# A change to a kernel

A Trainium2 kernel in raw Bass. Each change is traced through the code before it is run; then its result is given, and at the end why.

## The inputs

From the reference program:

~~~python
D_MODEL = 1024
BATCH = 1
SEQ = 512
DEPTH = 1
EPS = 1e-6
CONV_WIDTH = 4
N_BRANCHES = 3
GMLP_WIDTH = D_MODEL
GMLP_GROUPS = 8
GMLP_GROUP_DIM = GMLP_WIDTH // GMLP_GROUPS
GMLP_CHUNK = 128
LRU_WIDTH = D_MODEL
LRU_HEADS = 8
LRU_HEAD_DIM = LRU_WIDTH // LRU_HEADS
LRU_C = 8.0
SSD_WIDTH = D_MODEL
SSD_HEAD_DIM = 64
SSD_HEADS = SSD_WIDTH // SSD_HEAD_DIM
SSD_GROUPS = 4
SSD_HEADS_PER_GROUP = SSD_HEADS // SSD_GROUPS
SSD_STATE = 128
SSD_CHUNK = 128
SSD_CONV_DIM = SSD_WIDTH + 2 * SSD_GROUPS * SSD_STATE
MLP_HIDDEN = 4 * D_MODEL
GMLP_IN = 2 * GMLP_WIDTH
LRU_IN = 2 * LRU_WIDTH
SSD_IN = SSD_WIDTH + SSD_CONV_DIM + SSD_HEADS
GATE_IN = N_BRANCHES * D_MODEL
D_IN = GMLP_IN + LRU_IN + SSD_IN + GATE_IN
SPLIT_POINTS = (GMLP_IN,
                GMLP_IN + LRU_IN,
                GMLP_IN + LRU_IN + SSD_WIDTH,
                GMLP_IN + LRU_IN + SSD_WIDTH + SSD_CONV_DIM,
                GMLP_IN + LRU_IN + SSD_IN)
DEPTH_2 = 2
MEM_LEN = 256
D_FF = 2816
def setup_inputs(seed=0):
    out = dict(first_inputs(seed))
    for name, value in second_inputs(seed + 1).items():
        if name != "x":
            out[name + "_2"] = value
    return out
def setup_inputs(seed=0):
    import zlib
    import numpy as np
    out = dict(_drawn_inputs(seed))
    spreads = {}
    factors = {'lru_b_r': 5.982,
     'lru_b_i': 3.912,
     'ffn1_norm_2': 5.429,
     'mix_norm_2': 3.491,
     'conf_dw_b_2': 6.214,
     'conf_ln_g_2': 36.245,
     'conf_ln_b_2': 36.623,
     'xa_norm_2': 8.0,
     'mem_norm_2': 8.0,
     'ffn2_norm_2': 8.0,
     'final_norm_2': 32.283}
    for name, (base, spread) in spreads.items():
        noise = np.random.default_rng([zlib.crc32(name.encode()), seed]).standard_normal(out[name].shape)
        drawn = base * np.exp(spread * noise) if base else spread * noise
        out[name] = __import__('jax').numpy.asarray(drawn.astype(out[name].dtype))
    for name, factor in factors.items():
        out[name] = (out[name] * factor).astype(out[name].dtype)
    return out
~~~

## The kernel

This version passes the check below. Parts that the changes do not touch are left out, as marked.

~~~python
from contextlib import ExitStack
import numpy as np
import concourse.bass as bass
from concourse import mybir
P = 128
S = 512
D = 1024
KT = D // P
NB = S // P
MEM = 256
EPS = 1e-6
LN_EPS_2 = 1e-5
# ... lines 13 to 106 left out
class Signal:
    marks = {}
    def __init__(self, sem, name):
        self.sem, self.name, self.n = sem, name, 0
    def mark(self, *key):
        self.n += 1
        Signal.marks[self.name, key] = self.n
        return 1
    def at(self, *key):
        return Signal.marks.get((self.name, key), 1)
# ... lines 117 to 126 left out
def build_program(nc, A, out):
    names = [n for n, _, _ in PHASES]
    last_pair = TOTAL - 1
    with ExitStack() as ctx:
        def sb(name, shape, dt=F32):
            return ctx.enter_context(nc.sbuf_tensor(name, shape, dt))
        def sem(name):
            return ctx.enter_context(nc.semaphore(name))
        def signal(name):
            return Signal(sem(name), name)
        raw = sb("raw", [P, 2, KT, 256])
        w_hi = sb("w_hi", [P, 2, KT, P], F32R)
        w_lo = sb("w_lo", [P, 2, KT, P], F32R)
        xn_hi = sb("xn_hi", [P, KT * S], F32R)
        xn_lo = sb("xn_lo", [P, KT * S], F32R)
        y_hi = sb("y_hi", [P, KT * S], F32R)
# ... lines 143 to 152 stand in the diff
        small = sb("small", [P, 256])
        size = 37 * S + 8
        arena_at = (nc.sbuf_base + 31) // 32 * 32
        arena = sb("arena", [P, size])
        mix_shape = [P, KT // 2, 4, HALF]
# ... lines 158 to 163 stand in the diff
            return temps[:, i * S:i * S + n]
        def at(off, *shape):
            n = int(np.prod(shape))
            assert off + n <= size, (off, shape, size)
            v = arena[:, off:off + n]
            if len(shape) == 1:
                return v
            dims = "abcd"[:len(shape)]
            return v.rearrange(f"p ({' '.join(dims)}) -> p {' '.join(dims)}", **dict(zip(dims[:-1], shape[:-1])))
# ... lines 173 to 184 left out
        s_const, s_par, s_gw, s_gb, s_lw, s_sp, s_mem, s_pos, s_out = (sem("s_" + n) for n in (
            "const_in", "params_in", "gmlp_w_in", "gmlp_rows_in", "lru_w_in", "ssd_params_in", "mem_in",
# ... lines 187 to 192 stand in the diff
        xbc_v, xbc_a = signal("s_xbc_vector"), signal("s_xbc_act")
        ssd_v, ssd_a = signal("s_ssd_vector"), signal("s_ssd_act")
        z_v, z_a = signal("s_z_vector"), signal("s_z_act")
        split_a, split_v = signal("s_split_hi"), signal("s_split_lo")
        trig_v, trig_a = signal("s_angles"), signal("s_sines")
        rope_v = signal("s_rope")
        conv_v, conv_a, conv_p = signal("s_conv_vector"), signal("s_conv_act"), signal("s_conv_pool")
        dsa_v, dsa_a = signal("s_dsa_vector"), signal("s_dsa_act")
        kv_a = signal("s_memory_keys_act")
        xa_v, xa_a = signal("s_cross_vector"), signal("s_cross_act")
        s_dve, s_act = sem("s_vector_chain"), sem("s_act_chain")
        s_row, s_rows_out = [sem(f"s_head_row{i}") for i in range(2)], sem("s_rows_out")
        loads_free = signal("s_loads_free")
        block_p = signal("s_block_product")
        sum_v, op_a, op_v = signal("s_weight_block_sum"), signal("s_weight_block_hi"), signal("s_weight_block_lo")
        seed_a, gone_v = signal("s_bank_seeded"), signal("s_block_evacuated")
        square_a = signal("s_fp32_square")
        mix_v, mix_a, mix_lo_v = signal("s_token_mix"), signal("s_token_mix_hi"), signal("s_token_mix_lo")
        T = S
# ... lines 212 to 278 left out
        def source(name, i):
# ... lines 280 to 310 left out
            if name[0] == "f":
                layer, part = int(name[3]), int(name[4])
# ... lines 313 to 340 left out
        mean_step, square_step, root_step = 20, 23, 25
# ... lines 342 to 347 stand in the diff
        def weights_part(w, n, k):
# ... lines 349 to 361 left out
        adds = {x: a for a, x in enumerate(x for x in products if x[1])}
        first_products, PRODUCTS_EACH = 8, 3
        products_left = products[PRODUCTS_EACH * (26 - first_products):]
        tap_buffers = [tmp(1), stat[:, :], tmp(4), tmp(5)]
# ... lines 366 to 402 left out
        def operand(n, m, nk):
            if m in block_sums:
                at_ = block_sums[m][n % 2] * T
# ... lines 406 to 442 left out
        def ssd_pe(pe, take, turn, panel_of_gb):
# ... lines 444 to 450 left out
            for g in range(4):
# ... lines 452 to 465 left out
                for o in range(2):
                    bank = take(("st", g, o), (ssd_v, ("st", g, o)), rest_in)
# ... lines 468 to 471 left out
                for r in range(4):
                    if r % 2 == 0:
                        bank = take(("y", g, r // 2), (ssd_v, ("y", g, r // 2)), rest_in)
# ... lines 475 to 482 left out
                    if r % 2:
                        if r == 1:
                            pe.wait_ge(ssd_v.sem, ssd_v.at("st", g, 1))
                        carried = take(("carried", g, r // 2), (ssd_v, ("carried", g, r // 2)),
                                       (1,) if (g, r) == (3, 3) else rest_in)
                        for c in range(1, NB):
# ... lines 489 to 495 stand in the diff
                w = (b + 1) * P
                if b == 0:
                    pe.wait_ge(rope_v.sem, rope_v.at("tile", l, "k", hh // 2))
                pair_banks = [take(("s", l, s + x), (dsa_v, ("s", l, s + x)), score_in) for x in range(2)]
                for x in range(2):
                    o = 64 * x
                    pe.matmul(pair_banks[x][:, 0:w], cut(qkv, hh // 2)[o:o + 64, b * P:(b + 1) * P],
                              cut(qkv, 4 + hh // 2)[o:o + 64, 0:w], start=True, stop=True)\
# ... lines 504 to 511 stand in the diff
            obank = None
            for i in range(-3, len(steps)):
# ... lines 514 to 517 left out
                if i == mean_step:
# ... lines 519 to 521 left out
                if i not in kv_pause and i <= 30:
                    half_kv(l, i + 3 if i < kv_pause[0] else i + 1)
                if i >= 0:
                    b, hh = steps[i]
                    if i == len(steps) - 1:
                        part_of_mixed(l, 0, (2, 3))
                    if hh == 0:
                        obank = take(("o", l, b), (dsa_v, ("o", l, b)), out_in[b % 2])
# ... lines 530 to 536 left out
                if 0 <= i + 1 < len(steps):
                    pe.wait_ge(dsa_a.sem, dsa_a.at("exp", l, i + 1))
                    turn(("p", l, i + 1), [att_p(i + 1)[:, t * P:(t + 1) * P] for t in range(steps[i + 1][0] + 1)],
# ... lines 540 to 546 left out
        def cross_pe(pe, l, take, turn, half_query, part_of_output):
# ... lines 548 to 560 left out
            for i in range(-3, len(cross_steps)):
# ... lines 562 to 581 left out
                if 0 <= i + 1 < len(cross_steps):
                    pe.wait_ge(xa_a.sem, xa_a.at("p", l, i + 1))
                    turn(("xp", l, i + 1), [xp[(i + 1) % 2][:, t * P:(t + 1) * P] for t in range(2)],
# ... lines 585 to 590 left out
        def _(pe):
# ... lines 592 to 600 left out
            def take(key, until, among=None):
# ... lines 602 to 608 left out
                    s_, k_ = banks["until"][b]
                    pe.wait_ge(s_.sem, s_.at(*k_))
# ... lines 611 to 616 stand in the diff
                    m = pe.transpose(bank[0:src.shape[1], o * P:o * P + src.shape[0]], src,
                                     ident[0:src.shape[0], 0:src.shape[0]])
                m.then_inc(full.sem, full.mark(*key))
            def panel(k, bank, hi, lo, tiles, n, ready=None):
                m = None
                for kt in tiles:
                    if ready:
                        ready(k, kt)
                    for t, (a, b) in enumerate(((w_hi, hi), (w_hi, lo), (w_lo, hi))):
# ... lines 626 to 630 left out
            def pair(name, i, n, q, first, second, width, ready=None, after=None):
                if not isinstance(n, int) or n >= 2:
                    pe.wait_ge(s_free, n - 1)
                for k, (hi, lo) in enumerate((first, second)):
# ... lines 635 to 645 left out
            def blocks(name):
# ... lines 647 to 670 left out
                for i in range(4):
                    n, every = P0[name] + i, range(nk // 2)
                    take(("blocks", name, i), (gone_v, (name, i, "x")))
                    take(("extra", name, i), (gone_v, (name, i, "q22")))
# ... lines 675 to 698 left out
                    product(i, MIX4, w, every, False)
# ... lines 700 to 705 stand in the diff
            def by_tile(sig, key, panel_=0):
                def ready(k, kt):
                    if k == panel_:
                        pe.wait_ge(sig.sem, sig.at(*key, kt))
# ... lines 710 to 717 left out
            pe.wait_ge(s_const, 16)
            pe.wait_ge(s_par, 16 * len(BATCHES[0]))
            def turn_params(b):
                n = sum(c for _, c in BATCHES[b])
                turn(("par", b), [prow[0:n, b, :]], (turn_v, ("par", b)))
            turn_params(0)
            for j in range(KT):
# ... lines 725 to 727 left out
                turn(("xs", j), [xs[:, t, j * P:(j + 1) * P] for t in range(NB)], (norm_v, ("lo", 0, j)))
            pe.wait_ge(s_wlo, 2)
            for kt in range(KT):
                pe.wait_ge(norm_v.sem, norm_v.at("lo", 0, kt))
                for t, (a, b) in enumerate(((w_hi, n_hi), (w_hi, n_lo), (w_lo, n_hi))):
# ... lines 733 to 782 left out
                     by_tile(gmlp_v, ("lo",), 1) if (name, i) == ("ga", 0) else None,
# ... lines 784 to 805 left out
            def half_kv(l, x):
# ... lines 807 to 842 left out
                        pe.wait_ge(norm_v.sem, norm_v.at("lo", 6 + 5 * l, kt))
# ... lines 844 to 848 left out
            def part_of_mixed(l, k, tiles):
                n = P0[f"mwo{l}"]
                if tiles[0] == 2:
                    pe.wait_ge(s_free, n - 1 + k)
                    pe.wait_ge(s_wlo, 2 * n + k + 1)
                    pe.wait_ge(conv_v.sem, conv_v.at("short_lo", l, 1))
# ... lines 855 to 857 left out
                for kt in tiles:
                    if kt < 2:
                        pe.wait_ge(conv_v.sem, conv_v.at("lo", l, kt))
# ... lines 861 to 865 left out
            def part_of_output(l, k, tiles):
# ... lines 867 to 874 left out
                for kt in tiles:
                    pe.wait_ge(xa_v.sem, xa_v.at("lo", l, kt))
                    for t, (a, b) in enumerate(((w_hi, hi), (w_hi, lo), (w_lo, hi))):
# ... lines 878 to 885 left out
                    pe.wait_ge(lru_v.sem, lru_v.at("lo", KT - 1))
# ... lines 887 to 893 left out
            ssd_pe(pe, take, turn, panel_of_gb)
# ... lines 895 to 902 stand in the diff
            gemm("wo", y, ready=by_tile(split_v, ("merged",)))
            for p in range(4):
                gemm(f"up{p}", xn, ready=None if p else by_tile(norm_v, ("lo", 1)), after=None if p else sums_after_first(1))
# ... lines 906 to 909 left out
            def both_sums(i, k):
# ... lines 911 to 918 stand in the diff
                    for j in range(0, KT, 2):
                        turn(("mem", j), [mem_in[:, t, (j + d) * P:(j + d + 1) * P] for d in range(2) for t in range(2)],
# ... lines 921 to 923 left out
            def out_first_half(i, k):
                if (i, k) == (2, 1):
                    pe.wait_ge(norm_a.sem, norm_a.at("gained", 3))
                    for t in range(NB):
                        turn(("out", t, 0), [cut(h_gained, j)[:, t * P:(t + 1) * P] for j in range(4)], (turn_a, ("out", t, 0)))
            def rotate(l, key, among=None):
                kind_, t = key
                pe.wait_ge(s_free, P0[{"qi": "qidx", "ki": "kidx"}.get(kind_, kind_) + str(l)] + t // 2 + 1)
                bank = take(("rot", l) + key, (rope_v, ("rot", l) + key), among)
                if kind_ == "ki":
                    twice = take(("twice", l), (rope_v, ("tile", l, "ki", 0)))
# ... lines 935 to 937 left out
                    pe.matmul(twice[:, :], twofold[:, 0, :], kw[0:64, :], start=True, stop=True)\
                      .then_inc(full.sem, full.mark("rot", l, *key))
                    return
                pe.matmul(bank[:, :], rot, rope_tile(key), start=True, stop=True)\
                  .then_inc(full.sem, full.mark("rot", l, *key))
# ... lines 943 to 982 left out
            for l in range(2):
                def ffn(f, r):
                    for part in range(3):
                        first, last = (f, l, part) == ("f1", 0, 0), (f, l, part) == ("f2", 1, 2)
                        gemm(f"{f}u{l}{part}", normed_for(f"{f}u{l}{part}"), ready=None if part else by_tile(norm_v, ("lo", 2 if first else r)),
                             after=memory if (f, l, part) == ("f1", 0, 1) else None if part else both_sums if first else sums_after_first(r),
                             unroll=(f, l, part) == ("f1", 0, 1))
                        if part < 2:
                            blocks(f"{f}d{l}{part}")
                            continue
                        gemm(f"{f}d{l}{part}", inner_of(f"{f}d{l}{part}"), ready=y_ready(BASE[f"{f}d{l}{part}"][2], FFN_PARTS[part]),
# ... lines 994 to 1002 left out
                for kt in range(KT):
                    pe.wait_ge(norm_v.sem, norm_v.at("lo", r + 1, kt))
                    for t, (a, b) in enumerate(((key_hi, hi), (key_hi, lo), (key_lo, hi))):
# ... lines 1006 to 1008 left out
                between_panels(l, 0)
# ... lines 1010 to 1016 stand in the diff
                    pair(f"mwo{l}", i, n, n % 2, inner_of(f"mwo{l}"), inner_of(f"mwo{l}"), S)
# ... lines 1018 to 1022 left out
                cross_pe(pe, l, take, turn, half_query, part_of_output)
# ... lines 1024 to 1028 left out
            bank = take(("norm", 14), (norm_v, ("var", 14)))
            pe.wait_ge(norm_v.sem, norm_v.at("summed", 14, KT - 1))
            for t in range(NB):
                m = pe.matmul(bank[:, t:t + 1], stat[:, t * P:(t + 1) * P], ones[:, 0:1], start=True, stop=True)
            m.then_inc(full.sem, full.mark("norm", 14))
            pe.wait_ge(s_free, TOTAL)
            pe.wait_ge(norm_a.sem, norm_a.at("gained", KT - 1))
            for t in range(NB):
                turn(("out", t, 1), [cut(h_gained, 4 + j)[:, t * P:(t + 1) * P] for j in range(4)],
# ... lines 1038 to 1040 left out
        def ssd_act(act, link, after_panel_of_gb):
            for g in range(4):
# ... lines 1043 to 1047 left out
                def exponentials(r):
# ... lines 1049 to 1054 left out
                    part = slice(64 * (r % 2), 64 * (r % 2) + 64)
                    act.activation(head_exp[r // 2][part, :], row_of(g, r)[part, :], ACT.Exp)\
                       .then_inc(ssd_a.sem, ssd_a.mark("row", g, r))
                exponentials(0)
                for r in range(4):
# ... lines 1060 to 1063 left out
                    if r < 3:
                        exponentials(r + 1)
# ... lines 1066 to 1071 stand in the diff
                act.wait_ge(s_free, P0[f"conv{l}"] + 2)
            else:
                src, w, acc = hc[k][:, t:t + S], col("sc_dw_2", (l * 3 + t) * 2 + k), tmp(2 + k)
                act.wait_ge(conv_v.sem, conv_v.at("short_in", l))
# ... lines 1076 to 1082 left out
                    act.wait_ge(conv_p.sem, conv_p.at("add", l, a - 4))
# ... lines 1084 to 1088 left out
        def dsa_act(act, l, prep, product):
# ... lines 1090 to 1103 left out
            def conv_silu(k):
                act.wait_ge(conv_v.sem, conv_v.at("ln", l, k))
                act.activation(cv[k], cv[k], ACT.Silu, scale=col("conf_ln_g_2", 2 * l + k),
                               bias=col("conf_ln_b_2", 2 * l + k)).then_inc(conv_a.sem, conv_a.mark("y", l, k))
            for i in range(-2, len(steps)):
                s, p = i + 2, kv_finished(i)
                if s < len(steps):
                    b, hh = steps[s]
                    w, c = (b + 1) * P, 8 * (b % 2) + hh
# ... lines 1113 to 1118 stand in the diff
                if i == len(steps) - 3:
                    conv_silu(0)
# ... lines 1121 to 1145 left out
                        act.activation(cut(mixed_, 2 + k), tmp(2 + k), ACT.Copy).then_inc(conv_a.sem, conv_a.mark("hi", l, 2 + k))
# ... lines 1147 to 1152 left out
                        act.activation(cut(mixed_, k), cv[k], ACT.Copy).then_inc(conv_a.sem, conv_a.mark("hi", l, k))
# ... lines 1154 to 1194 left out
                           .then_inc(xa_a.sem, xa_a.mark("hi", l, 2 * x + d))
        @block.scalar
        def _(act):
# ... lines 1198 to 1346 left out
            def seed(name, i, which):
# ... lines 1348 to 1353 left out
                dst, value = {"y": (y, x), "z": (z, x), "w": (w, z)}[which]
# ... lines 1355 to 1384 left out
            def root(r, n=S):
                act.wait_ge(norm_v.sem, norm_v.at("var", r))
                act.activation(stat[:, 0:n], stat[:, 0:n], ACT.Sqrt).then_inc(norm_a.sem, norm_a.mark("std", r))
            def norm_tile(r, j, gain=None, g0=0):
                if gain:
                    act.activation(cut(norm_buffers(r)[0], j), cut(h, j), ACT.Copy, scale=col(gain, g0 + j))\
                       .then_inc(norm_a.sem, norm_a.mark("hi", r, j))
                if j >= 3:
                    act.wait_ge(norm_v.sem, norm_v.at("summed", r, j - 2))
                act.activation(tmp(j % 2) if j else stat[:, :], cut(h, j), ACT.Square)\
                   .then_inc(norm_a.sem, norm_a.mark("square", r, j))
            def follow(name, r, gain=None, g0=0, more_of=None):
                def more(i, k, n):
# ... lines 1398 to 1401 left out
                    norm_tile(r, 2 * i + k, gain, g0)
# ... lines 1403 to 1408 stand in the diff
                act.activation(tmp(2 + j % 2) if j else tmp(4), cut(h, j), ACT.Square, scale=col("final_norm_g", j))\
# ... lines 1410 to 1417 left out
                           .then_inc(turn_a.sem, turn_a.mark("out", t, 0))
# ... lines 1419 to 1424 stand in the diff
                act.wait_ge(s_x[t], 16)
# ... lines 1426 to 1439 left out
                   .then_inc(norm_a.sem, norm_a.mark("hi", 0, j))
# ... lines 1441 to 1497 left out
                    act.activation(cut(b_hi, g), tmp(4 + g % 2), ACT.Copy).then_inc(gmlp_a.sem, gmlp_a.mark("hi", g))
# ... lines 1499 to 1542 left out
                act.activation(cut(b_hi, j), cut(lru_y, j), ACT.Copy).then_inc(lru_a.sem, lru_a.mark("hi", j))
# ... lines 1544 to 1553 left out
                    act.wait_ge(lru_v.sem, lru_v.at("lo", KT - 1))
# ... lines 1555 to 1585 left out
            def group_squares(g):
                for k in range(2):
                    if k == 0:
                        act.wait_ge(z_v.sem, z_v.at("gated", 2 * g + 1))
# ... lines 1590 to 1595 stand in the diff
            def group_norm(g):
                for k in range(2):
                    act.wait_ge(z_v.sem, z_v.at("y", 2 * g + k))
                    act.activation(cut(b_hi, 2 * g + k), tmp(4 + k), ACT.Copy).then_inc(z_a.sem, z_a.mark("hi", 2 * g + k))
            for i in range(NPAIR["z"]):
                n = P0["z"] + i
                q = n % 2
                for k in range(2):
# ... lines 1604 to 1606 left out
                        act.wait_ge(s_free, n)
                    if i >= 1:
# ... lines 1609 to 1614 stand in the diff
                    else:
                        ins.then_inc(z_a.sem, z_a.mark("silu", 2 * i))
# ... lines 1617 to 1621 left out
            for i in range(NPAIR["cgate"]):
                n = P0["cgate"] + i
                q = n % 2
                for k in range(2):
# ... lines 1626 to 1629 left out
                    ins = act.activation(cut(c_gate, 2 * i + k), G[2 * q + k][:, :], ACT.Sigmoid,
                                         bias=col("b_gate", 16 + 2 * i + k))
# ... lines 1632 to 1637 stand in the diff
                    if (i, k) == (1, 0):
                        group_norm(3)
# ... lines 1640 to 1664 left out
            for l in range(2):
# ... lines 1666 to 1679 left out
                for p, (name, i, k) in enumerate(mix):
# ... lines 1681 to 1689 left out
                    if name == "conv" and i == 1:
                        act.wait_ge(conv_v.sem, conv_v.at("gate", l, k))
# ... lines 1692 to 1741 left out
        def ssd_dve(dve, link, after_panel_of_gb):
# ... lines 1743 to 1766 left out
            for g in range(4):
# ... lines 1768 to 1779 left out
                dve.tensor_tensor(cb[:, :, :], B[BANK.get(("cb", g), 0)][:, :].rearrange("p (c l) -> p c l", c=NB),
                                  causal[:, None, :].to_broadcast([P, NB, P]), ALU.mult)\
# ... lines 1782 to 1797 left out
                for r in range(1, 4):
# ... lines 1799 to 1801 left out
                    if r == 3:
# ... lines 1803 to 1808 stand in the diff
            dve.scalar_tensor_tensor(x, x, small[:, 184 + 2 * g + k:185 + 2 * g + k], B[BANK.get(("y", g, k), 0)][:, :],
# ... lines 1810 to 1818 left out
        def rope(dve, link, l, key, part):
            x = rope_tile(key)
            dve.wait_ge(full.sem, full.at("rot", l, *key))
            dve.tensor_tensor(part, B[BANK.get(("rot", l) + key, 0)][:, :], sincos_r[:, 1, :], ALU.mult)\
               .then_inc(rope_v.sem, rope_v.mark("rot", l, *key))
            plain = B[BANK.get(("twice", l), 0)][:, :] if key[0] == "ki" else x
            link(dve.tensor_tensor(x, plain, sincos_r[:, 0, :], ALU.mult))
            dve.tensor_tensor(x, x, part, ALU.add).then_inc(rope_v.sem, rope_v.mark("tile", l, *key))
            dve.wait_ge(rope_v.sem, rope_v.at("tile", l, *key))
# ... lines 1828 to 1855 left out
        def dsa_dve(dve, link, l, lo_of, prep_lo):
            mixed_ = inner_of(f"mwo{l}")
            def mean():
                dve.wait_ge(full.sem, full.at("cln", l, 0))
                dve.tensor_scalar(stat[:, :], B[BANK.get(("cln", l, 0), 0)][:, :], 1.0 / 256, None, ALU.mult)\
                   .then_inc(conv_v.sem, conv_v.mark("stat", l, 0))
                dve.wait_ge(conv_v.sem, conv_v.at("stat", l, 0))
# ... lines 1863 to 1866 left out
                dve.tensor_tensor(tmp(4), tmp(4), tmp(5), ALU.add).then_inc(conv_v.sem, conv_v.mark("summand", l, 1))
# ... lines 1868 to 1890 left out
            def out_lo(b):
                dve.wait_ge(split_a.sem, split_a.at("dsa", l, b))
                lo_of(block_of(mixed_[1], b), out_bank(l, b), block_of(mixed_[0], b)).then_inc(split_v.sem, split_v.mark("dsa", l, b))
            def conv_lo():
                for k in range(2):
                    dve.wait_ge(conv_a.sem, conv_a.at("hi", l, k))
                    lo_of(cut(mixed_[1], k), cv[k], cut(mixed_[0], k)).then_inc(conv_v.sem, conv_v.mark("lo", l, k))
            for i in range(-3, len(steps)):
                if i == square_step + 1:
                    dve.wait_ge(full.sem, full.at("cln", l, 1))
                    dve.tensor_scalar(stat[:, :], B[BANK.get(("cln", l, 1), 0)][:, :], 1.0 / 256, LN_EPS_2, ALU.mult, ALU.add)\
                       .then_inc(conv_v.sem, conv_v.mark("stat", l, 1))
# ... lines 1903 to 1916 left out
                if i == short_step + 1:
                    for k in range(2):
                        dve.wait_ge(conv_a.sem, conv_a.at("hi", l, 2 + k))
                        lo_of(cut(mixed_[1], 2 + k), tmp(2 + k), cut(mixed_[0], 2 + k)).then_inc(conv_v.sem, conv_v.mark("short_lo", l, k))
                if i == mean_step - 4:
# ... lines 1922 to 1929 stand in the diff
                if i == root_step + 1:
                    for k in range(2):
                        dve.tensor_tensor(cv[k], cv[k], stat[:, :], ALU.mult).then_inc(conv_v.sem, conv_v.mark("ln", l, k))
            out_tok(NB - 1)
            out_lo(NB - 1)
        def cross_dve(dve, link, l, lo_of, prep_lo, query):
# ... lines 1936 to 1957 left out
                        dve.wait_ge(xa_a.sem, xa_a.at("hi", l, 2 * x + d))
                        lo_of(cut(inner_of(f"xo{l}")[1], 2 * x + d), B[BANK.get(("xo", l, x, d), 0)][:, :],
                              cut(inner_of(f"xo{l}")[0], 2 * x + d))\
                            .then_inc(xa_v.sem, xa_v.mark("lo", l, 2 * x + d))
        @block.vector
        def _(dve):
# ... lines 1964 to 2004 left out
            def lo_of(dst, value, hi):
                return dve.tensor_tensor(dst, value, hi.bitcast(F32), ALU.subtract)
# ... lines 2007 to 2049 left out
            def mix_lo(name, p, kind_, values):
                dve.wait_ge(mix_a.sem, mix_a.at(name, p, kind_))
                lo_of(m_lo[:, p, kind_, :], values[kind_], m_hi[:, p, kind_, :]).then_inc(mix_lo_v.sem, mix_lo_v.mark(name, p, kind_))
# ... lines 2053 to 2136 left out
            def follow(name, scale, r, gain=None, g0=0, more_of=None):
                def body(i, n, q, landed):
                    for k in range(2):
# ... lines 2140 to 2151 left out
                        norm_tile(r, j, gain, g0)
# ... lines 2153 to 2158 stand in the diff
                    hi, lo = norm_buffers(r)
                    dve.scalar_tensor_tensor(cut(lo, j), cut(h, j), col(gain, g0 + j), cut(hi, j).bitcast(F32),
                                             ALU.mult, ALU.subtract).then_inc(norm_v.sem, norm_v.mark("lo", r, j))
                if j:
                    if j > 1:
                        dve.wait_ge(norm_v.sem, norm_v.at("summed", r, j - 1))
                    dve.wait_ge(norm_a.sem, norm_a.at("square", r, j))
                    dve.tensor_tensor(stat[:, :], stat[:, :], tmp(j % 2), ALU.add)\
                       .then_inc(norm_v.sem, norm_v.mark("summed", r, j))
            def norm_var(r, n=S):
                dve.wait_ge(full.sem, full.at("norm", r))
                dve.tensor_scalar(stat[:, 0:n], B[BANK.get(("norm", r), 0)][:, 0:n], 1.0 / D, EPS, ALU.mult, ALU.add)\
                   .then_inc(norm_v.sem, norm_v.mark("var", r))
            def norm_rstd(r, n=S, dst=rstd):
                dve.wait_ge(norm_a.sem, norm_a.at("std", r))
                link(dve.reciprocal(dst[:, 0:n], stat[:, 0:n]))
            def squared_relu(name, r=None):
                def body(i, n, q, landed):
# ... lines 2177 to 2179 left out
                    def low(k):
                        dve.wait_ge(s_yh, 2 * i + (BASE[name][1] + k + 1))
                        lo_of(cut(y_lo, 2 * i + k), tmp(4 + k), cut(y_hi, 2 * i + k)).then_inc(s_yl, 1)
# ... lines 2183 to 2241 left out
                def squares(ins):
# ... lines 2243 to 2245 left out
            def swiglu(name, r=None, more=None):
                def body(i, n, q, landed):
# ... lines 2248 to 2254 left out
                    if last:
# ... lines 2256 to 2275 left out
                        lo_of(cut(inner_of(name)[1], i), odd, cut(inner_of(name)[0], i)).then_inc(s_yl, 1)
# ... lines 2277 to 2300 left out
                    lo_of(cut(inner_of(name)[1], i), tmp(2 + q), cut(inner_of(name)[0], i)).then_inc(s_yl, 1)
# ... lines 2302 to 2320 left out
            def gained_square(j):
                if j:
                    if j > 1:
                        dve.wait_ge(norm_v.sem, norm_v.at("summed", 4, j - 1))
                    dve.wait_ge(norm_a.sem, norm_a.at("square", 4, j))
                    dve.tensor_tensor(tmp(4), tmp(4), tmp(2 + j % 2), ALU.add).then_inc(norm_v.sem, norm_v.mark("summed", 4, j))
            def both_vars():
                dve.wait_ge(full.sem, full.at("norm", 4))
                dve.wait_ge(norm_v.sem, norm_v.at("var", 2))
                link(dve.tensor_scalar(rstd[:, :], stat[:, :], EPS, None, ALU.mult))
                dve.scalar_tensor_tensor(tmp(4), B[BANK.get(("norm", 4), 0)][:, :], 1.0 / D, rstd[:, :], ALU.mult, ALU.add)\
# ... lines 2332 to 2335 left out
            def normed_h(j):
                dve.scalar_tensor_tensor(cut(h, j), cut(h, j), col("final_norm_g", j), stat[:, :], ALU.mult, ALU.mult)\
# ... lines 2338 to 2354 left out
            for t in range(2):
# ... lines 2356 to 2360 left out
                link(dve.bn_aggr(small[:, s0 + 12:s0 + 14], small[:, s0:s0 + 12]))
                ins = dve.scalar_tensor_tensor(x_sums[:, t:t + 1], small[:, s0 + 12:s0 + 13], small[:, s0 + 12:s0 + 13],
                                               small[:, s0 + 13:s0 + 14], ALU.mult, ALU.add)
            link(ins)
            def params_out(b):
                n = sum(c for _, c in BATCHES[b])
                dve.wait_ge(full.sem, full.at("par", b))
                dve.tensor_copy(par[:, b * P:b * P + n], B[BANK.get(("par", b), 0)][:, 0:n])\
# ... lines 2369 to 2384 left out
                dve.wait_ge(norm_a.sem, norm_a.at("hi", 0, j))
                dve.scalar_tensor_tensor(cut(n_lo, j), B[BANK.get(("xs", j), 0)][:, :], col("norm_mix_g", j),
                                         cut(n_hi, j).bitcast(F32), ALU.mult, ALU.subtract)\
                   .then_inc(norm_v.sem, norm_v.mark("lo", 0, j))
# ... lines 2389 to 2441 left out
            def mixed_lo(g):
                dve.wait_ge(gmlp_a.sem, gmlp_a.at("hi", g))
                lo_of(cut(b_lo, g), tmp(4 + g % 2), cut(b_hi, g)).then_inc(gmlp_v.sem, gmlp_v.mark("lo", g))
# ... lines 2445 to 2448 left out
                        dve.wait_ge(gmlp_v.sem, gmlp_v.at("lo", g - 2))
# ... lines 2450 to 2531 left out
            def lru_lo(j):
                dve.wait_ge(lru_a.sem, lru_a.at("hi", j))
                lo_of(cut(b_lo, j), cut(lru_y, j), cut(b_hi, j)).then_inc(lru_v.sem, lru_v.mark("lo", j))
# ... lines 2535 to 2597 left out
            ssd_dve(dve, link, after_panel_of_gb)
            def group_squares(g):
# ... lines 2600 to 2605 stand in the diff
            def group_norm(g):
                for k in range(2):
                    j = 2 * g + k
                    dve.scalar_tensor_tensor(tmp(4 + k), cut(xbc, j), col("ssd_norm_g", j), rstd[:, :], ALU.mult, ALU.mult)\
                       .then_inc(z_v.sem, z_v.mark("y", j))
                for k in range(2):
                    j = 2 * g + k
                    dve.wait_ge(z_a.sem, z_a.at("hi", j))
                    lo_of(cut(b_lo, j), tmp(4 + k), cut(b_hi, j)).then_inc(z_v.sem, z_v.mark("lo", j))
            for i in range(NPAIR["z"]):
                n = P0["z"] + i
                q = n % 2
                for k in range(2):
# ... lines 2619 to 2625 left out
                    dve.tensor_tensor(cut(xbc, 2 * i + k), cut(xbc, 2 * i + k), tmp(2 + k), ALU.mult)\
                       .then_inc(z_v.sem, z_v.mark("gated", 2 * i + k))
# ... lines 2628 to 2642 left out
            for i in range(NPAIR["cmix"]):
                n = P0["cmix"] + i
                q = n % 2
                for k in range(2):
# ... lines 2647 to 2658 left out
                    lo_of(cut(y_lo, j), cut(merged, j), cut(y_hi, j)).then_inc(split_v.sem, split_v.mark("merged", j))
# ... lines 2660 to 2665 left out
            def memory(i):
# ... lines 2667 to 2671 left out
                if i == 2:
# ... lines 2673 to 2676 left out
                    dve.tensor_tensor(stat[:, 0:MEM], mem_squares[:, 0:MEM], mem_squares[:, MEM:2 * MEM], ALU.add)\
                       .then_inc(norm_v.sem, norm_v.mark("summed", 3, KT - 1))
# ... lines 2679 to 2702 left out
            for l in range(2):
# ... lines 2704 to 2721 left out
                ins.then_inc(conv_v.sem, conv_v.mark("pads", l))
                mix = [(name, i, k) for name in MIX for i in range(NPAIR[name + "0"]) for k in range(2)]
                for p, (name, i, k) in enumerate(mix):
# ... lines 2725 to 2728 left out
                    if p == 1:
# ... lines 2730 to 2735 left out
                        dve.reciprocal(rstd[:, :], stat[:, :]).then_inc(rope_v.sem, rope_v.mark("rstd", l))
# ... lines 2737 to 2740 left out
                    if name == "conv":
# ... lines 2742 to 2746 left out
                        if name == "conv" and i == 1:
                            ins.then_inc(conv_v.sem, conv_v.mark("gate", l, k))
# ... lines 2749 to 2755 left out
                    if (name, i, k) == ("conv", 4, 1):
# ... lines 2757 to 2759 left out
                        ins.then_inc(conv_v.sem, conv_v.mark("short_in", l))
# ... lines 2761 to 2802 left out
            dve.wait_ge(full.sem, full.at("norm", 14))
            dve.tensor_scalar(x_sums, B[BANK.get(("norm", 14), 0)][:, 0:NB], 1.0 / D, EPS, ALU.mult, ALU.add)\
# ... lines 2805 to 2817 left out
        def _(pool):
# ... lines 2819 to 2841 left out
            for l in range(2):
                for (kind_, t, k), a in adds.items():
# ... lines 2844 to 2846 left out
                        pool.wait_ge(conv_p.sem, conv_p.at("add", l, adds[kind_, t - 1, k]))
                    for x in range(2):
                        part = slice(x * S // 2, (x + 1) * S // 2)
                        ins = pool.tensor_tensor(acc[:, part], acc[:, part], tap_buffers[a % 4][:, part], ALU.add)
                    ins.then_inc(conv_p.sem, conv_p.mark("add", l, a))
                    if (kind_, t, k) == ("short", 2, 1):
                        for x in range(2):
                            pool.wait_ge(conv_p.sem, conv_p.at("add", l, adds["short", 2, x]))
                            pool.tensor_tensor(tmp(2 + x), tmp(2 + x), bg[x], ALU.mult)\
                                .then_inc(conv_p.sem, conv_p.mark("short", l, x))
def constants():
    i = np.arange(P)
    ident = np.eye(P, dtype=np.float32)
    ones = np.ones((P, P), np.float32)
    causal = (i[None, :] >= i[:, None]).astype(np.float32)
    rot = np.zeros((P, P), np.float32)
    for m in range(P):
        if m % 64 < 32:
            rot[m + 32, m] = -1.0
        else:
            rot[m - 32, m] = 1.0
    qcausal = np.where(i[None, :] <= i[:, None], 0.0, NEG).astype(np.float32)
    freq = np.float32(10000.0) ** (-np.arange(0, 64, 2, dtype=np.float32) / np.float32(64))
    return np.concatenate([ident, ones, causal, rot, qcausal, np.tile(freq, 4)[:, None].astype(np.float32)], axis=1)
NAMES = ["x", "norm_mix_g", "w_in", "b_gate", "gmlp_ln_g", "gmlp_ln_b", "gmlp_w_s", "gmlp_b_s", "lru_conv_w", "lru_conv_b",
         "lru_w_r", "lru_b_r", "lru_w_i", "lru_b_i", "lru_lambda", "ssd_conv_w", "ssd_conv_b", "ssd_dt_bias",
         "ssd_a_log", "ssd_d", "ssd_norm_g", "w_branch_a", "w_branch_b", "w_branch_c", "w_out", "norm_mlp_g",
         "w_mlp_up", "w_mlp_down", "final_norm_g", "mem_2", "positions_2", "ffn1_norm_2", "ffn1_w_gate_2",
# ... lines 2875 to 2877 left out
def kernel(**inputs):
    import concourse.bacc as bacc
    import concourse.bass_utils as bass_utils
    arrays = {f"in_{n}": np.ascontiguousarray(inputs[n]) for n in NAMES}
# ... lines 2882 to 2893 left out
~~~

## The check

Each version is built for the chip and then run in the instruction-level simulator with its race detector on. The run must end, and the outputs must be finite and agree with the reference within bounds. A version can fail by a data race, a semaphore race, a deadlock, NaN or inf, wrong values, a read of memory that it has not written, or a refusal by the build. The simulator fills memory that was never written with NaN and refuses most reads of bytes that still belong to an earlier tile.

## Change 1, to the kernel above

~~~diff
--- before.py
+++ after.py
@@ -143,10 +143,12 @@
         y_lo = sb("y_lo", [P, KT * S], F32R)
         n_hi, n_lo, b_hi, b_lo = y_hi, y_lo, xn_hi, xn_lo
         h = sb("h", [P, KT * S])
+        consts_at = (nc.sbuf_base + 31) // 32 * 32
         consts = sb("consts", [P, 5 * P + 1])
         ident, ones, causal, rot, qcausal = (consts[:, i * P:(i + 1) * P] for i in range(5))
         inv_freq = consts[:, 5 * P:5 * P + 1]
         par = sb("par", [P, 4 * P])
+        temps_at = (nc.sbuf_base + 31) // 32 * 32
         temps = sb("temps", [P, 6 * S])
         stat = sb("stat", [P, S])
         rstd = sb("rstd", [P, S])
@@ -158,6 +160,8 @@
         key_shape = [P, KT, INDEX]
         key_hi = nc.alloc_sbuf_tensor_at("key_hi", key_shape, F32R, offset=arena_at + 14 * S * 4)
         key_lo = nc.alloc_sbuf_tensor_at("key_lo", key_shape, F32R, offset=arena_at + (14 * S + KT * INDEX) * 4)
+        ones_r = nc.alloc_sbuf_tensor_at("ones_r", [P, P], F32R, offset=consts_at + P * 4)
+        temps_r = nc.alloc_sbuf_tensor_at("temps_r", [P, 6 * S], F32R, offset=temps_at)
         m_hi = nc.alloc_sbuf_tensor_at("m_hi", mix_shape, F32R, offset=arena_at + 21 * S * 4)
         m_lo = nc.alloc_sbuf_tensor_at("m_lo", mix_shape, F32R, offset=arena_at + 29 * S * 4)
         def tmp(i, n=S):
@@ -187,6 +191,7 @@
             "pos_in", "out"))
         full = signal("s_bank_full")
         norm_a, norm_v = signal("s_norm_act"), signal("s_norm_vector")
+        sum_hi_a, sum_lo_v = signal("s_summands_hi"), signal("s_summands_lo")
         turn_a, turn_v = signal("s_turned_out_act"), signal("s_turned_out_vector")
         gmlp_v, gmlp_a, gmlp_p = signal("s_gmlp_vector"), signal("s_gmlp_act"), signal("s_gmlp_pool")
         lru_v, lru_a = signal("s_lru_vector"), signal("s_lru_act")
@@ -342,6 +347,9 @@
         short_step = 2
         kv_pause = (19, 20)
         last_selection = {i: n for n, i in enumerate((1, 5, 7, 9, 11, 13, 15, 17, 19), 7)}
+        PARTS_OF_SUM = {"norm": (0, 1), "both": (2, 3), "zsum": (1, 0), "cln": (5, 4)}
+        def parts_of_sum(what):
+            return [temps_r[:, x * S:(x + 1) * S] for x in PARTS_OF_SUM[what]]
         def raw_part(n, k):
             part = raw[:, n % 2, 4 * k:4 * k + 4, :] if n in BY_TOKEN else raw[:, n % 2, :, k * P:(k + 1) * P]
             return part.rearrange("p a b -> p (a b)") if n in BY_TOKEN else part
@@ -489,7 +497,7 @@
                             cs = slice(c * P, (c + 1) * P)
                             m = pe.matmul(carried[:, cs], st[:, c - 1, P * (r // 2):P * (r // 2) + P], ct[:, cs], start=True, stop=True)
                         m.then_inc(full.sem, full.mark("carried", g, r // 2))
-        def dsa_pe(pe, l, take, turn, half_kv, rotate, part_of_mixed):
+        def dsa_pe(pe, l, take, turn, sum_parts, half_kv, rotate, part_of_mixed):
             score_in, turned_in, sums_in, out_in = (2, 3), ((6, 7), (4, 5))[P0[f"xk{l}"] % 2], (0,), ((1,), (0,))
             def scores(s):
                 b, hh = steps[s]
@@ -504,8 +512,8 @@
                       .then_inc(full.sem, full.mark("s", l, s + x))
             def sums(step):
                 bank = take(("cln", l, step), (conv_v, ("stat", l, step)), sums_in)
-                pe.wait_ge(conv_v.sem, conv_v.at("summand", l, step))
-                pe.matmul(bank[:, :], ones, tmp(4), start=True, stop=True).then_inc(full.sem, full.mark("cln", l, step))
+                pe.wait_ge(sum_lo_v.sem, sum_lo_v.at("cln", l, step))
+                sum_parts(bank, "cln").then_inc(full.sem, full.mark("cln", l, step))
             def turn_out(b):
                 pe.wait_ge(dsa_v.sem, dsa_v.at("o", l, b))
                 turn(("ot", l, b), [o_tok[:, t * P:(t + 1) * P] for t in range(4)], (split_v, ("dsa", l, b)), out_in[b % 2])
@@ -611,6 +619,10 @@
                 banks["until"][b] = until
                 BANK[key] = b
                 return B[b]
+            def sum_parts(bank, what):
+                for t, part in enumerate(parts_of_sum(what)):
+                    m = pe.matmul(bank[:, :], ones_r[:, :], part, start=t == 0, stop=t == 1)
+                return m
             def turn(key, blocks, until, among=None):
                 bank, m = take(key, until, among), None
                 for o, src in enumerate(blocks):
@@ -700,6 +712,10 @@
                 pe.wait_ge(gone_v.sem, gone_v.at(name, 3, "y"))
             def norm_pe(r, n=S, among=None):
                 bank = take(("norm", r), (norm_v, ("var", r)), among)
+                if n == S:
+                    pe.wait_ge(sum_lo_v.sem, sum_lo_v.at("norm", r))
+                    sum_parts(bank, "norm").then_inc(full.sem, full.mark("norm", r))
+                    return
                 pe.wait_ge(norm_v.sem, norm_v.at("summed", r, KT - 1))
                 pe.matmul(bank[:, 0:n], ones, stat[:, 0:n], start=True, stop=True)\
                   .then_inc(full.sem, full.mark("norm", r))
@@ -895,8 +911,8 @@
             wide(False)
             def group_sums(g):
                 bank = take(("zsum", g), (z_v, ("var", g)))
-                pe.wait_ge(z_v.sem, z_v.at("squares", g))
-                pe.matmul(bank[:, :], ones, tmp(0), start=True, stop=True).then_inc(full.sem, full.mark("zsum", g))
+                pe.wait_ge(sum_lo_v.sem, sum_lo_v.at("zsum", g))
+                sum_parts(bank, "zsum").then_inc(full.sem, full.mark("zsum", g))
             gemm("z", normed, unroll=True, after=lambda i, k: group_sums(i - 1) if i and k else None)
             gemm("cgate", normed, unroll=True, after=lambda i, k: group_sums(3) if (i, k) == (0, 1) else None)
             gemm("cmix", branch, unroll=True, ready=by_tile(z_v, ("lo",)))
@@ -911,8 +927,8 @@
                 if (i, k) == (0, 0):
                     norm_pe(2)
                     bank = take(("norm", 4), (norm_v, ("var", 4)))
-                    pe.wait_ge(norm_v.sem, norm_v.at("summed", 4, KT - 1))
-                    pe.matmul(bank[:, :], ones, tmp(4), start=True, stop=True).then_inc(full.sem, full.mark("norm", 4))
+                    pe.wait_ge(sum_lo_v.sem, sum_lo_v.at("both", 4))
+                    sum_parts(bank, "both").then_inc(full.sem, full.mark("norm", 4))
             def memory(i, k):
                 if (i, k) == (0, 0):
                     pe.wait_ge(s_mem, 16)
@@ -1010,7 +1026,7 @@
                 for name in MIX[1:-1]:
                     gemm(f"{name}{l}", normed_for(f"{name}{l}"), unroll=True, after=between(name))
                 values(l)
-                dsa_pe(pe, l, take, turn, half_kv, rotate, part_of_mixed)
+                dsa_pe(pe, l, take, turn, sum_parts, half_kv, rotate, part_of_mixed)
                 wide(False)
                 for i in range(1, 4):
                     n = P0[f"mwo{l}"] + i
@@ -1066,6 +1082,8 @@
                     if r and 4 * g + r > 1:
                         after_panel_of_gb(4 * g + r - 1)
                 after_panel_of_gb(4 * g + 3)
+        def sum_hi(act, what, value, *key):
+            act.activation(parts_of_sum(what)[0], value, ACT.Copy).then_inc(sum_hi_a.sem, sum_hi_a.mark(what, *key))
         def tap_product(act, l, kind_, t, k):
             if kind_ == "conf":
                 src, w, acc = av[k][:, t:t + S], col("conf_dw_2", (l * CONV_TAPS + t) * 2 + k), cv[k]
@@ -1113,6 +1131,10 @@
                     act.wait_ge(dsa_v.sem, dsa_v.at("s", l, s))
                     act.activation(att_p(s)[:, 0:w], att_p(s)[:, 0:w], ACT.Exp, scale=-1.0, bias=small[:, s % 4:s % 4 + 1],
                                    accum_out=p_sums[:, c:c + 1]).then_inc(dsa_a.sem, dsa_a.mark("exp", l, s))
+                for at_, step in ((mean_step - 3, 0), (mean_step + 2, 1)):
+                    if i == at_:
+                        act.wait_ge(conv_v.sem, conv_v.at("summand", l, step))
+                        sum_hi(act, "cln", tmp(4), l, step)
                 if i == root_step:
                     act.wait_ge(conv_v.sem, conv_v.at("stat", l, 1))
                     act.activation(stat[:, :], stat[:, :], ACT.Sqrt).then_inc(conv_a.sem, conv_a.mark("std", l))
@@ -1403,6 +1425,12 @@
                     if more_of:
                         more_of(2 * i + k)
                 only_prep(name, more)
+                if r < 14:
+                    act.wait_ge(norm_v.sem, norm_v.at("summed", r, KT - 1))
+                    sum_hi(act, "norm", stat[:, :], r)
+                if r == 2:
+                    act.wait_ge(norm_v.sem, norm_v.at("summed", 4, KT - 1))
+                    sum_hi(act, "both", tmp(4), 4)
             def gained_square(j):
                 if j >= 3:
                     act.wait_ge(norm_v.sem, norm_v.at("summed", 4, j - 2))
@@ -1419,6 +1447,8 @@
             load_x(act, 2)
             load_x(act, 3)
             act.dma_start(consts[:, :], A["consts"]).then_inc(s_const, 16)
+            act.wait_ge(s_const, 16)
+            act.activation(ones_r[:, :], ones, ACT.Copy).then_inc(sum_hi_a.sem, sum_hi_a.mark("ones"))
             act.wait_ge(norm_v.sem, norm_v.at("one"))
             act.activation(small[:, 228:229], small[:, 229:230], ACT.Sqrt)
             for t in (2, 3):
@@ -1590,6 +1620,9 @@
                     if g >= 1:
                         act.wait_ge(full.sem, full.at("zsum", g - 1))
                     act.activation(tmp(k), cut(xbc, 2 * g + k), ACT.Square).then_inc(z_a.sem, z_a.mark("square", g, k))
+            def group_hi(g):
+                act.wait_ge(z_v.sem, z_v.at("squares", g))
+                sum_hi(act, "zsum", tmp(0), g)
             def group_root(g):
                 act.wait_ge(z_v.sem, z_v.at("var", g))
                 act.activation(stat[:, :], stat[:, :], ACT.Sqrt).then_inc(z_a.sem, z_a.mark("std", g))
@@ -1609,6 +1642,8 @@
                         act.wait_ge(z_v.sem, z_v.at("gated", 2 * i - 2 + k))
                     elif k == 0:
                         act.wait_ge(ssd_v.sem, ssd_v.at("out", 3, 1))
+                    if i and k == 0:
+                        group_hi(i - 1)
                     ins = act.activation(tmp(2 + k), G[2 * q + k][:, :], ACT.Silu)
                     if k == 1:
                         ins.then_inc(s_free, 1)
@@ -1632,6 +1667,7 @@
                     if k == 1:
                         ins.then_inc(s_free, 1)
                     if (i, k) == (0, 0):
+                        group_hi(3)
                         group_norm(2)
                     if (i, k) == (0, 1):
                         group_root(3)
@@ -1803,6 +1839,10 @@
                         skip(dve, g, 0)
                 after_panel_of_gb(4 * g + 3)
                 skip(dve, g, 1)
+        def sum_lo(dve, lo_of, what, value, *key):
+            hi, lo = parts_of_sum(what)
+            dve.wait_ge(sum_hi_a.sem, sum_hi_a.at(what, *key))
+            lo_of(lo, value, hi).then_inc(sum_lo_v.sem, sum_lo_v.mark(what, *key))
         def skip(dve, g, k):
             dve.wait_ge(full.sem, full.at("y", g, 2 * k + 1))
             x, e = cut(xbc, 2 * g + k), head_exp[k]
@@ -1922,8 +1962,12 @@
                     for k in range(2):
                         dve.wait_ge(conv_p.sem, conv_p.at("add", l, adds["conf", CONV_TAPS - 1, k]))
                     dve.tensor_tensor(tmp(4), cv[0], cv[1], ALU.add).then_inc(conv_v.sem, conv_v.mark("summand", l, 0))
+                if i == mean_step - 2:
+                    sum_lo(dve, lo_of, "cln", tmp(4), l, 0)
                 if i == mean_step + 1:
                     mean()
+                if i == mean_step + 2:
+                    sum_lo(dve, lo_of, "cln", tmp(4), l, 1)
                 if i == root_step:
                     dve.wait_ge(conv_a.sem, conv_a.at("std", l))
                     link(dve.reciprocal(stat[:, :], stat[:, :]))
@@ -2153,6 +2197,10 @@
                         if more_of:
                             more_of(j)
                 loop_pairs(dve, name, body, unroll=True)
+                if r < 14:
+                    sum_lo(dve, lo_of, "norm", stat[:, :], r)
+                if r == 2:
+                    sum_lo(dve, lo_of, "both", tmp(4), 4)
             def norm_tile(r, j, gain=None, g0=0):
                 if gain:
                     dve.wait_ge(norm_a.sem, norm_a.at("hi", r, j))
@@ -2600,6 +2648,7 @@
                 for k in range(2):
                     dve.wait_ge(z_a.sem, z_a.at("square", g, k))
                 dve.tensor_tensor(tmp(0), tmp(0), tmp(1), ALU.add).then_inc(z_v.sem, z_v.mark("squares", g))
+                sum_lo(dve, lo_of, "zsum", tmp(0), g)
             def group_rstd(g):
                 dve.wait_ge(full.sem, full.at("zsum", g))
                 scale_by(0, 1.0 / 256, B[BANK.get(("zsum", g), 0)], EPS, z_v, ("var", g), z_a, ("std", g))
~~~

### Trace

1. Hunks in order.
 - Addresses `consts_at` and `temps_at`, taken before `consts` and `temps`.
 - `ones_r` (F32R, over columns P to 2P of `consts`) and `temps_r` (F32R, over all of `temps`).
 - Signals `s_summands_hi`, `s_summands_lo`.
 - `PARTS_OF_SUM`, hi/lo slots of `temps`: norm 0/1, both 2/3, zsum 1/0, cln 5/4.
 - PE: `sum_parts` makes two F32R matmuls into one bank; used in `sums`, `norm_pe` when `n == S`, `group_sums`, `both_sums`.
 - ACT: `sum_hi` in the attention loop at steps 17 and 22, at the end of `follow`, in `group_hi`; a rounding copy of `ones` at the start.
 - DVE: `sum_lo` in the attention loop at 18 and 22, at the end of `follow`, in `group_squares`.

2. Addresses. `ones` is columns 128 to 255, byte offset 512; `ones_r` has `offset=consts_at + P * 4` = 512. `temps` has six slots of 512 floats; `temps_r` has the same size, and part x starts at `x * S`, as `tmp(x)` does. The base is rounded by the expression that `arena_at` uses, just before the allocation. No memory is added beyond the aliases.

3. Operands. Stationary [128,128] and moving [128,512], both F32R in SBUF; output 512 fp32, one bank, which meets the Trainium skill's PSUM rule of one bank per matmul. `start=t == 0, stop=t == 1`: first clears, second accumulates. Both operands are written under F32R names: ACT Copy for hi and `ones_r`, DVE subtract for lo. `lo_of` bitcasts `hi` to F32; `parts_of_sum` returns F32R slices, so that works. The last matmul carries the increment, and matmuls complete in order per the TensorE page.

4. `ones_r` written in place. ACT waits `s_const, 16`, so the DMA has landed. Does that wait block its own producer? The `dma_start` precedes it on the queue and its data come from DRAM, so no. Is the PE's first read after the write? PE waits `sum_lo_v`; DVE marked that after `sum_hi_a.at(what, ...)`, which is at least 2 because `mark("ones")` is 1, and the semaphore counts ACT completions. The write therefore precedes. Value 1.0 rounds to itself, so plain readers of `ones` such as norm 14 keep their value. An early plain reader of `ones` on PE, if there is one in left-out lines, cannot be checked; the write comes before the ACT work for norm 0, whose `("lo", 0, kt)` PE waits for before its first projection.

5. `follow`, norm. `norm_tile` squares into `tmp(j % 2)` for j ≥ 1; j = 6 uses `tmp(0)`, j = 7 `tmp(1)`. ACT then waits `("summed", r, 7)`, by which DVE has consumed both (summed 7 waits on summed 6). `sum_hi` writes `tmp(0)` from `stat`. DVE `sum_lo` waits `sum_hi_a`, which came after summed 7 completed, so the read-after-write on `stat` within DVE is covered by a semaphore too. It writes `tmp(1)`. PE waits `("norm", r)` on `sum_lo_v`.
 Is there a cycle? ACT reaches the wait after its own square 7; DVE summed 7 needs only that square and h. DVE then waits on ACT's next instruction. No PE work lies in between beyond what square 7 already needed. Closed.

6. When is `tmp(0)` or `tmp(1)` overwritten next? Before the change PE read only `stat`. `norm_var` waits `full.at("norm", r)` on DVE, and ACT's `root` waits `var`, so anything after these is ordered. The bodies of `swiglu`, `squared_relu` and the mix stage before `norm_var` are left out; the printed pieces use `tmp(2 + q)` and `tmp(4 + k)`, not slots 0 and 1. Not decided further.

7. r = 2, both. `gained_square` accumulates in `tmp(4)` with squares in `tmp(2 + j % 2)`. ACT waits `("summed", 4, 7)` and writes `tmp(2)`; j = 6 used slot 2 and j = 7 slot 3, both consumed. DVE writes `tmp(3)` after `("both", 4)`. DVE issues `more_of(7)` inside the loop before `sum_lo`, so ACT's wait is met even though DVE's norm `sum_lo` stands between: ACT does norm hi first, then both hi, the same order as DVE.
 Can `swiglu` write `tmp(2)` before the norm-4 matmuls have read it? Norm 4 follows norm 2 on PE. `both_vars` uses `rstd` as scratch (`rstd = stat * EPS`) while `stat` holds the variance, so it belongs before the square root and `norm_rstd(2)`; it waits `full.at("norm", 4)`. Evacuations that need the reciprocal come after that. Closed on that reading.

8. zsum. ACT squares into `tmp(0)`, `tmp(1)`; DVE adds into `tmp(0)` and marks `squares`; ACT `group_hi(g)` waits that and writes `tmp(1)`, which DVE has finished reading. DVE then computes `tmp(0) - tmp(1)` in place, same addresses element by element. PE reads after `sum_lo`. The next squares on ACT wait `full.at("zsum", g - 1)`, raised now by the second matmul, so both slots are protected.

9. Deadlock in z? ACT at (i, 0) calls `group_hi(i - 1)` before `Silu` of (i, 0), so DVE's `squares(i - 1)` must not wait for that silu. The call sites of `group_squares` are left out on both engines. PE runs `group_sums(i - 1)` at (i, 1), which asks for the squares during pair i or earlier. For g = 3, ACT calls `group_hi(3)` at cgate (0, 0), and the printed end of that body, from `if k == 1` through the (0, 1) branch, has no `group_squares(3)`; a call at the end of each z iteration fits. Then `squares(i - 1)` needs gated 2i-1, from iteration i-1, and for i of 2 or more `full.at("zsum", i - 2)`, which PE raises at (i-1, 1), and no cycle arises. `group_norm(2)` after `group_hi(3)` likewise fits DVE doing squares 3 before it.

10. cln, step 0. DVE i = 16 waits the last conf adds on Pool, writes `tmp(4)`, marks summand 0. ACT i = 17 waits it and writes `tmp(5)`, a tap buffer; Pool's last adds have ended, through DVE's wait. DVE i = 18 writes `tmp(4)` in place. PE at 20 waits `sum_lo_v`. DVE i = 21 `mean()` waits `full ("cln", l, 0)` first, so its later `tmp(4)` + `tmp(5)` sum does not overtake PE.

11. cln, step 1. Summand 1 is marked in DVE i = 21; ACT waits it at 22, after exp(24); DVE `sum_lo` at 22; PE at 23; DVE reads the bank at 24. Could DVE at 22 wait for ACT 22 while ACT waits for scores DVE makes later? ACT i = 22 needs s = 24. DVE starts at -3 where ACT starts at -2 with s = i + 2, so DVE's s appears to be i + 3, and s = 24 belongs to i = 21. ACT also waits for DVE 21, which waits PE 20, which needs DVE 18 and exp(21), issued at ACT 19. Every edge points backwards. Closed on the printed loop bounds.

12. Signals. `sum_hi_a` is incremented only by ACT and `sum_lo_v` only by DVE, each in program order; keys (what, r), (what, g), (what, l, step) are distinct, and the string separates them. `norm_pe` for memory, with a smaller n, keeps the old path and still uses `stat`. Norm 14 is excluded by `r < 14` and uses its own matmul.

13. Accuracy. hi plus lo restores the fp32 sum closely, since lo is the remainder after rounding; the bank accumulates in fp32. Wrong values are not expected.

14. Weighing. No printed line gives a failure. The riskiest access is slots 0 to 3 of `temps` held until PE reads them; `full.at("norm", r)` in `norm_var` and `full.at("norm", 4)` in `both_vars` close it. What remains are unseen users of `tmp(0)`, `tmp(1)` and `tmp(5)` and the unseen `group_squares` sites; a race or a deadlock there is possible but not shown. The forecast is a pass.

Verdict before the run: it passes the check (chance of passing: 77 in 100).

### Result

The version read memory that it had not written, or went out of bounds.

~~~text
RuntimeError: Attempt to read data for sbuf tensor consts (id: 14) accessed memory that's potentially conflicting with
  - ones_r_51 (line 163, 
~~~

## Trying a fix

The message, cut inside its conflict list, says that a read through `consts` met bytes now held by `ones_r`. The change lays `ones_r` at `consts_at + P * 4`, exactly the columns called `ones`, and ACT's rounding copy writes them under the new name. Step 4 checked only value and order. `norm_pe` with n below S and norm 14 still read `ones` through `consts`; which reader stopped the run is not shown. A repair must let every later reader use the name that wrote the bytes. A separate 512-byte row is doubtful: the printed buffers take 212516 bytes, and the Trainium skill's SBUF page gives about 208 KiB, 212992. Rebinding `ones` to an F32 view of `ones_r` also reaches left-out readers; the copy alone must read `consts`. No printed reader of `temps` shows the same slip.

~~~diff
--- before.py
+++ after.py
@@ -162,4 +162,5 @@
         key_lo = nc.alloc_sbuf_tensor_at("key_lo", key_shape, F32R, offset=arena_at + (14 * S + KT * INDEX) * 4)
         ones_r = nc.alloc_sbuf_tensor_at("ones_r", [P, P], F32R, offset=consts_at + P * 4)
+        ones = ones_r[:, :].bitcast(F32)
         temps_r = nc.alloc_sbuf_tensor_at("temps_r", [P, 6 * S], F32R, offset=temps_at)
         m_hi = nc.alloc_sbuf_tensor_at("m_hi", mix_shape, F32R, offset=arena_at + 21 * S * 4)
@@ -1449,5 +1450,5 @@
             act.dma_start(consts[:, :], A["consts"]).then_inc(s_const, 16)
             act.wait_ge(s_const, 16)
-            act.activation(ones_r[:, :], ones, ACT.Copy).then_inc(sum_hi_a.sem, sum_hi_a.mark("ones"))
+            act.activation(ones_r[:, :], consts[:, P:2 * P], ACT.Copy).then_inc(sum_hi_a.sem, sum_hi_a.mark("ones"))
             act.wait_ge(norm_v.sem, norm_v.at("one"))
             act.activation(small[:, 228:229], small[:, 229:230], ACT.Sqrt)
~~~

After the copy, the fp32 matmuls of norm 3 and norm 14 read the bytes through `ones_r`, with the value 1.0 unchanged; `lo_of` already reads F32R bytes through such a view. No memory and no semaphore count is added. The risks are a left-out reader of `ones` ahead of the copy, a refusal of the in-place copy across two names, and a hidden conflict of `temps` with `temps_r`. A pass is more likely than not. Chance of passing: 66 in 100.

The patched version passed the check.

The pass confirms that reading through the `ones_r` view clears the refusal, and that ACT's copy from `consts` into the same bytes is allowed. Which reader stopped the run stays unshown. The patch only renames operands: instructions, bytes and order stay, so it quiets the check, giving up nothing. "No printed reader of `temps`" rests on left-out lines for `tmp(4)` and `tmp(5)` after "cln", for `tmp(2 + q)` after "both" and for the tap buffers. The try's "must let every later reader use the name that wrote the bytes" was too strict: a fresh write under `consts` before such a read, or a row apart if it fitted, would also meet the rule. The patched version was not run on a chip.

## Why change 1 failed

The rule, from the stated check and the message, is that bytes written under one tensor's name belong to that tensor until they are written again under another; equal values do not matter. Before the change no printed line wrote these columns except the DMA into `consts`, so reads through that name were allowed.

On a chip the bytes would hold 1.0 before and after, so by the code only the checker objects; not run there.

The trace in hindsight. Step 4 met the place and asked the wrong question: "Value 1.0 rounds to itself, so plain readers of `ones` such as norm 14 keep their value." It tested the value and the order, and assumed without checking that bytes rewritten under one name may be read under the other. Step 12 then passed the two printed readers that remain: it said the memory norm "keeps the old path and still uses `stat`" and that norm 14 "uses its own matmul", without noting that each has `ones`, then a slice of `consts`, as an operand.

Step 2 compared only the addresses and sizes of the aliases. Setting the single write to `ones_r` beside the unchanged line that slices `consts` into `ident, ones, causal, rot, qcausal` would have shown it. The `temps` alias differs: the squares of "norm" and "zsum" rewrite a slot through `tmp(...)` before the printed adds of those sums read it that way again; for "both", "cln" and the tap buffers the lines between are left out, but the patched version keeps this alias and passed. Step 14's "No printed line gives a failure" was false, and so was its list of what remains, which names only unseen users and sites while two printed readers of `ones` were open.

To carry over. When a change lays a second tensor over bytes of an existing one and writes it, list every later read of those bytes, through either name, and see that the name it uses is the one that last wrote them, by a fresh write under that name or by moving the read to the other; an equal value does not satisfy the simulator's ownership check.
